# A change to a kernel

A Trainium2 kernel in raw Bass. Each change is traced through the code before it is run; then its result is given, and at the end why.

## The inputs

From the reference program:

~~~python
D_MODEL = 1024
BATCH = 1
SEQ = 256
DEPTH = 4
DEC_BATCH = 1
DEC_SEQ = 1024
PAST_LEN = 512
GRID_W = 64
N_MIXERS = 3
N_A = (DEPTH + 2) // 3
N_B = (DEPTH + 1) // 3
N_C = DEPTH // 3
BRANCH = D_MODEL
HEAD_DIM = 64
N_HEADS = BRANCH // HEAD_DIM
KV_HEADS = 4
GROUPS = N_HEADS // KV_HEADS
MLA_Q_LORA = 384
MLA_KV_LORA = 256
MLA_NOPE = 64
MLA_ROPE = 32
MLA_V = HEAD_DIM
WINDOW = 128
Q_BLOCK = 128
ROPE_THETA = 10000.0
EPS = 1e-6
NEG_INF = -1e30
MLA_IN = MLA_Q_LORA + MLA_KV_LORA + MLA_ROPE + BRANCH
GQA_IN = N_HEADS * HEAD_DIM + 2 * KV_HEADS * HEAD_DIM + BRANCH
kernel_name = "hybrid_diffusion_prefix_mla_gqa_swa_step"
F32 = jnp.float32
_drawn_inputs = setup_inputs
def setup_inputs(seed: int = 0) -> dict:
    key = jax.random.key(seed)
    ks = jax.random.split(key, 26)
    nrm = jax.random.normal
    D = D_MODEL
    return {
        "x_prompt": nrm(ks[0], (BATCH, SEQ, D), F32),
        "x_sample": nrm(ks[1], (DEC_BATCH, DEC_SEQ, D), F32),
        "cache_mla_ckv": nrm(ks[2], (DEC_BATCH, N_A, PAST_LEN, MLA_KV_LORA), F32),
        "cache_mla_kpe": nrm(ks[3], (DEC_BATCH, N_A, PAST_LEN, MLA_ROPE), F32),
        "cache_gqa_k": nrm(ks[4], (DEC_BATCH, N_B, PAST_LEN, KV_HEADS, HEAD_DIM), F32),
        "cache_gqa_v": nrm(ks[5], (DEC_BATCH, N_B, PAST_LEN, KV_HEADS, HEAD_DIM), F32),
        "cache_swa_k": nrm(ks[6], (DEC_BATCH, N_C, PAST_LEN, KV_HEADS, HEAD_DIM), F32),
        "cache_swa_v": nrm(ks[7], (DEC_BATCH, N_C, PAST_LEN, KV_HEADS, HEAD_DIM), F32),
        "c": nrm(ks[8], (DEC_BATCH, D), F32),
        "c_ctx": nrm(ks[9], (D,), F32),
        "norm_g": 1.0 + 0.1 * nrm(ks[10], (DEPTH, D), F32),
        "w_ada": 0.5 * D ** -0.5 * nrm(ks[11], (DEPTH, D, 3 * D), F32),
        "b_ada": 0.01 * nrm(ks[12], (DEPTH, 3 * D), F32),
        "w_out": BRANCH ** -0.5 * nrm(ks[13], (DEPTH, BRANCH, D), F32),
        "mla_w_in": D ** -0.5 * nrm(ks[14], (N_A, D, MLA_IN), F32),
        "mla_q_norm": 1.0 + 0.1 * nrm(ks[15], (N_A, MLA_Q_LORA), F32),
        "mla_w_uq": MLA_Q_LORA ** -0.5 * nrm(ks[16], (N_A, MLA_Q_LORA, N_HEADS * (MLA_NOPE + MLA_ROPE)), F32),
        "mla_kv_norm": 1.0 + 0.1 * nrm(ks[17], (N_A, MLA_KV_LORA), F32),
        "mla_w_ukv": MLA_KV_LORA ** -0.5 * nrm(ks[18], (N_A, MLA_KV_LORA, N_HEADS * (MLA_NOPE + MLA_V)), F32),
        "gqa_w_in": D ** -0.5 * nrm(ks[19], (N_B, D, GQA_IN), F32),
        "gqa_q_norm": 1.0 + 0.1 * nrm(ks[20], (N_B, HEAD_DIM), F32),
        "gqa_k_norm": 1.0 + 0.1 * nrm(ks[21], (N_B, HEAD_DIM), F32),
        "swa_w_in": D ** -0.5 * nrm(ks[22], (N_C, D, GQA_IN), F32),
        "swa_sink": nrm(ks[23], (N_C, N_HEADS), F32),
        "final_norm_g": 1.0 + 0.1 * nrm(ks[24], (D,), F32),
    }
def setup_inputs(seed=0):
    import zlib
    import numpy as np
    out = dict(_drawn_inputs(seed))
    spreads = {}
    factors = {'cache_mla_ckv': 8.0,
     'cache_mla_kpe': 8.0,
     'cache_gqa_k': 8.0,
     'cache_gqa_v': 8.0,
     'cache_swa_k': 6.772,
     'cache_swa_v': 5.69,
     'b_ada': 4.088,
     'mla_q_norm': 8.0,
     'gqa_q_norm': 8.0,
     'swa_sink': 8.0}
    for name, (base, spread) in spreads.items():
        noise = np.random.default_rng([zlib.crc32(name.encode()), seed]).standard_normal(out[name].shape)
        drawn = base * np.exp(spread * noise) if base else spread * noise
        out[name] = __import__('jax').numpy.asarray(drawn.astype(out[name].dtype))
    for name, factor in factors.items():
        out[name] = (out[name] * factor).astype(out[name].dtype)
    return out
~~~

## The kernel

This version passes the check below. Parts that the changes do not touch are left out, as marked.

~~~python
from contextlib import ExitStack
import numpy as np
import concourse.bass as bass
from concourse import mybir
ALU = mybir.AluOpType
ACT = mybir.ActivationFunctionType
AX = mybir.AxisListType
F32 = mybir.dt.float32
F16 = mybir.dt.float16
P = 128
BANK = 512
D = 1024
KD = D // P
LAT, CTX, PAST = 1024, 256, 512
TOK = LAT + CTX
KEYS = PAST + TOK
NKT = KEYS // P
HEADS, KVH, HD = 16, 4, 64
QLORA, KVLORA, ROPE = 384, 256, 32
MLA_QK = HD + ROPE
# ... lines 21 to 24 left out
MAX_UNIT = 16.0
# ... lines 26 to 33 left out
        self.base = 0
    def done(self, n):
        self.base += n
def above_zero(value):
    return not isinstance(value, int) or value > 0
def peeled(eng, n, body):
    body(0, True, n == 1)
    if n > 3:
        with eng.Fori(1, n - 1) as i:
            body(i, False, False)
    else:
        for i in range(1, n - 1):
            body(i, False, False)
    if n > 1:
        body(n - 1, False, True)
def at(i, n=1):
    return slice(i, i + n) if isinstance(i, int) else bass.ds(i, n)
class Program:
    def __init__(self, nc, I, O):
        self.nc, self.I, self.O = nc, I, O
# ... lines 54 to 56 left out
        sb = lambda name, shape, dt: self.top.enter_context(nc.sbuf_tensor(name, shape, dt))
# ... lines 58 to 65 left out
        self.par = sb("params", [P, DEPTH * KD + KD + DEPTH * 24 + 2 * 3 + 2 * 2 + 4 + 16], F32)
        self.sc = sb("silu_c", [P, KD, 2], F32)
        self.ada = sb("ada", [P, 2, 24, 2], F32)
# ... lines 69 to 88 left out
        sb = lambda name, shape, dt: stack.enter_context(self.nc.sbuf_tensor(f"{name}_{n}", shape, dt))
# ... lines 90 to 127 left out
    def start(self, nxt, CK, cache):
        nc, I, S = self.nc, self.I, self.sem
        stack, sb, bank = self.phase()
# ... lines 131 to 134 left out
        s_row, s_ev = S("ada_row"), S("ada_row_taken")
# ... lines 136 to 144 left out
        own = sb("ada_w", [P, 2, 3, KD, P], F32)
# ... lines 146 to 165 left out
        NC = len(TOK_CHUNKS)
        parts = [(c, k) for c in range(NC) for k in range(KD)]
# ... lines 168 to 172 left out
        with nc.Block() as block:
# ... lines 174 to 195 left out
            def _(act):
# ... lines 197 to 218 left out
                for n in range(NC * KD):
                    k, cols, made, gain, shift = place(n)
# ... lines 221 to 282 left out
            def _(dve):
# ... lines 284 to 304 left out
                def product(n):
                    k, cols, made, gain, shift = place(n)
# ... lines 307 to 309 left out
                def low(n):
                    k, cols, made, gain, shift = place(n)
# ... lines 312 to 381 left out
    def out_norm(self, layer, nxt=(), kind=None, CK=None, cache=None):
        nc, I, S = self.nc, self.I, self.sem
        final = kind is None
        stack, sb, bank = self.phase()
# ... lines 386 to 398 left out
        s_whi, s_wlo, s_z, s_ev = S("w_hi"), S("w_lo"), S("z_ready"), S("z_taken")
# ... lines 400 to 405 left out
        NC = len(TOK_CHUNKS)
        done, bank_of, last_in = (0, KD), [], {}
# ... lines 408 to 690 left out
    def project(self, T, KT, weights, rhs, chunks, ring_n, groups, slots, nxt, v_weights=None, begun=False):
        nc = self.nc
        N = chunks[-1][0] + chunks[-1][1]
        stack, sb, bank = self.phase()
        S = self.sem
# ... lines 696 to 726 left out
        s_whi, s_wlo, s_z, s_ev = S("w_hi"), S("w_lo"), S("z_ready"), S("z_taken")
# ... lines 728 to 745 left out
        turn = 0
        for g in groups:
            g["last"] = g["tiles"][-1]
            for t in g["tiles"]:
                owner[t] = g
            if "gate" in g:
                slot = g["last"] % ring_n
# ... lines 753 to 759 left out
            turn = g["s3"] = max(turn, g["s2b"] + (1 if nrm or rope else 0))
# ... lines 761 to 766 left out
                cum["add"] += len(g["tiles"]) - 1
# ... lines 768 to 1007 left out
        s_zn.done(sum(1 for g in posts if g.get("norm") and g.get("rope")))
# ... lines 1009 to 1016 left out
    def values(self, KT, W, lhs, first_kt, cache, new_v, kind, Q, K, pro=None):
        nc = self.nc
        stack, sb, bank = self.phase()
        S = self.sem
# ... lines 1021 to 1042 left out
        with nc.Block() as block:
# ... lines 1044 to 1064 left out
            def _(act):
# ... lines 1066 to 1072 left out
                for n in range(made):
                    kt = first_kt + n
# ... lines 1075 to 1088 left out
            def _(dve):
# ... lines 1090 to 1096 left out
                for n in range(made):
                    kt = first_kt + n
# ... lines 1099 to 1135 left out
    def middle(self, layer_n, CQ, CK, Q, K, pro):
        nc, I = self.nc, self.I
        stack, sb, bank = self.phase()
        S = self.sem
        ROPES, NOPES, KEYT = 4, 8, 8
        SLOTS, DEPTH_W, LANDING, BATCH = 5, 4, 4, 5
        uq, uk, uv = I["mla_uq"][layer_n], I["mla_uk"][layer_n], I["mla_uv"][layer_n]
        QK_, KK_ = QLORA // P, KVLORA // P
# ... lines 1144 to 1160 left out
        units = [(t, kind, j, c0, n) for t, (kind, j) in enumerate(tiles) for c0, n in columns_of[kind]]
# ... lines 1162 to 1173 left out
        for w, t in enumerate(weighted):
            kind, j = tiles[t]
            src = {"rope": uq[j % 12], "nope": uq[(4 + j) % 12], "key": uk[j]}[kind]
            nk = KK_ if kind == "key" else QK_
            after = done_with[weighted[w - DEPTH_W]] if w >= DEPTH_W else 0
            turn = weighted[w - DEPTH_W] + 1 if w >= DEPTH_W else -1
# ... lines 1180 to 1215 left out
        s_whi, s_wlo, s_z, s_ev = S("w_hi"), S("w_lo"), S("z_ready"), S("z_taken")
# ... lines 1217 to 1248 left out
        with nc.Block() as block:
            @block.sync
            def _(sp):
                def load(n):
                    if above_zero(n - LANDING + 1):
                        sp.wait_ge(s_wlo.h, s_wlo.base + n - LANDING + 1)
                    _, _, src, _, nk, _, _ = pieces[n]
# ... lines 1256 to 1292 left out
            def _(act):
                pro["act_first"](act)
                def split_hi(n):
                    _, _, _, dst, nk, after, _ = pieces[n]
# ... lines 1297 to 1301 left out
                for t in range(-1, NT):
# ... lines 1303 to 1309 left out
                    for u in of_tile[t]:
# ... lines 1311 to 1324 left out
                        elif kind == "value":
                            act.activation(staged[batch_of(j) % 2][:, :, 0, j % BATCH], src.rearrange("p (h d) -> p h d", d=HD),
                                           ACT.Copy, scale=1.0 / W_SCALE).then_inc(s_hi.h, 1)
# ... lines 1328 to 1341 left out
            def _(dve):
                pro["dve_first"](dve)
                def split_lo(n):
                    _, _, _, dst, nk, after, _ = pieces[n]
# ... lines 1346 to 1350 left out
                for t in range(-1, NT):
# ... lines 1352 to 1356 left out
                    for u in of_tile[t]:
# ... lines 1358 to 1362 left out
                        if kind == "value":
                            out = staged[batch_of(j) % 2][:, :, :, j % BATCH]
                            dve.scalar_tensor_tensor(out[:, :, 1], src.rearrange("p (h d) -> p h d", d=HD), 1.0 / W_SCALE,
                                                     out[:, :, 0], ALU.mult, ALU.subtract).then_inc(s_lo.h, 1)
# ... lines 1367 to 1379 left out
                    if t in turns_cos:
# ... lines 1381 to 1383 left out
                        dve.wait_ge(s_ev.h, s_ev.base + evicted[done_with[2 * g + 1]])
                        dve.tensor_tensor(ob[:, 0], z[:, 2 * g], self.cos[:], ALU.mult)
                        dve.tensor_tensor(ob[:, 1], z[:, 2 * g + 1], self.cos[:], ALU.mult).then_inc(s_d.h, 1)
                    if t in turns_sin:
# ... lines 1388 to 1391 left out
                        dve.tensor_tensor(y, z[:, 2 * g], self.sin[:], ALU.mult).then_inc(s_d.h, 1)
                    if t in turns_sum:
# ... lines 1394 to 1396 left out
                        dve.tensor_tensor(ob[:, 1], ob[:, 1], y, ALU.add).then_inc(s_st2.h, 1)
# ... lines 1398 to 1400 left out
            def _(pool):
                self.wait_gates(pool)
                pool.memset(K[MLA_QK:MLA_QK + 1, :, 1, :], MAX_UNIT).then_inc(s_row.h, 1)
# ... lines 1404 to 1407 left out
            def _(pe):
                for u, (t, kind, j, c0, n) in enumerate(units):
# ... lines 1410 to 1415 left out
                    if u >= 3:
                        if units[u - 3][1] == "rope":
                            pe.wait_ge(s_ev.h, s_ev.base + evicted[u - 2])
                        else:
                            pe.wait_ge(s_lo.h, s_lo.base + split[u - 2])
                    for h0 in range(0, n, BANK):
                        hn = min(BANK, n - h0)
                        cols = slice(c0 + h0, c0 + h0 + hn)
# ... lines 1424 to 1448 left out
    def wait_gates(self, eng):
        for sem, stored in self.gates_out:
            eng.wait_ge(sem.h, stored)
# ... lines 1452 to 1459 left out
        for dst, src in moves:
# ... lines 1461 to 1464 left out
        for dst, src in ((Q[:, h % 3, 0], q), (Q[0:HD, h % 3, 1], q[0:HD])):
# ... lines 1466 to 1469 left out
        for dst, src in ((K[0:HD, kv % 2, 0], k[0:HD]), (K[HD:P, kv % 2, 0], k[0:HD]), (K[0:HD, kv % 2, 1], k[HD:P])):
            sp.dma_start(dst, src).then_inc(s_lk.h, 16)
    def attention(self, kind, Q, K, ada_layer, nxt, make_values, v_home=None, o_home=None):
        nc = self.nc
        S = self.sem
        stack, sb, bank = self.phase()
        mla, swa = kind == 0, kind == 2
        scale = (MLA_QK if mla else HD) ** -0.5
        mrow = MLA_QK if mla else HD
        wide = 3 * P + KD * 32
        VC = 2 * HD + 1
        if v_home is None:
            V = sb("v_lo_hi_one", [P, 2, NKT, VC + 1], F16)
# ... lines 1483 to 1489 stand in the diff
            rows = self.cos[:, 0:3 * P]
            sc32 = self.cos[:, 3 * P:3 * P + KD * 32].rearrange("p (k m) -> p k m", k=KD)
            A = self.ada[:, ada_layer % 2]
            ada_bias = self.par[:, self.off_b + 24 * ada_layer:self.off_b + 24 * (ada_layer + 1)]
        if swa:
            sink = self.par[:, self.par.shape[1] - 16:]
            es32 = sb("exp_sink", [P, 3, 3, 4], F32)
            sink_raw = sb("sink_raw", [P, HEADS], F32)
# ... lines 1498 to 1501 left out
        units = [(0, 512), (512, 512), (LAT, CTX)]
# ... lines 1503 to 1525 left out
        NS = len(steps)
        last_of = {u: max(j for j, s in enumerate(steps) if s[0] == u) for u in range(3)}
        def maxima_of(u):
            q0, nq = units[u]
            found = []
            for t in range(nq // P):
                if u == 2:
                    found.append(("max", u, t, 0, PAST + LAT, CTX, []))
                elif not swa:
                    found += [("max", u, t, c, c * 512, 512, []) for c in range(3)]
                else:
                    i = q0 // P + t
                    lo, hi = max(i - 1, 0), min(i + 1, LAT // P - 1)
                    masks = ([(0, 1)] if lo == i - 1 else []) + ([((hi - lo) * P, 0)] if hi == i + 1 else [])
                    found += [("max", u, t, 0, 0, PAST, []), ("max", u, t, 1, PAST + lo * P, (hi - lo + 1) * P, masks)]
            return found
        first_of = {u: min(j for j, s in enumerate(steps) if s[0] == u) for u in range(3)}
# ... lines 1543 to 1560 stand in the diff
                made = [(0, e) for e in own[j]] + [(1, e) for e in ahead[j]]
                if j in out_step[b]:
                    made.append((0, ("out", out_step[b][j])))
# ... lines 1564 to 1570 stand in the diff
        ring = [(b, n) for b in range(2) for n in range(len(stream[b]))]
        ring += [None] * (-len(ring) % R)
        place = {bn: n for n, bn in enumerate(ring) if bn}
        before_all = [e for step in ahead for e in step]
# ... lines 1575 to 1577 left out
        def items(b, j, last):
            if last and b == 1:
                return [n for n in at_step[b][j] if stream[b][n][0] == 0 and stream[b][n][1][0] != "out"]
            return at_step[b][j]
        def entry_bank(i, b, n):
            if isinstance(i, int) and i < 0:
                return MB[sum(d for d, e in stream[b][:n]) % 2]
# ... lines 1585 to 1593 stand in the diff
                return so_far(p + P2, on_pool) - so_far(P2 - 1, on_pool)
            return sum(((q % NS) in pooled) == on_pool for q in range(p + 1))
        def wait_lo(eng, i, p):
            on_pool = (p % P2) % NS in pooled
            s = s_pp if on_pool else s_pl
            eng.wait_ge(s.h, s.base + i * so_far(P2 - 1, on_pool) + so_far(p, on_pool))
# ... lines 1600 to 1603 left out
        s_row, s_sc, s_p32, s_ph, s_pl, s_av = (S("ones_beside_v"), S("scores"), S("p_f32"), S("p_hi"), S("p_lo"), S("pv"))
        s_me, s_red, s_m4, s_neg, s_mr = S("max_entry"), S("max_part"), S("max_row"), S("neg_max"), S("m_in_q")
        s_ev, s_den, s_rd, s_on = S("o_taken"), S("den_sink"), S("rden"), S("o_normed")
        s_tr, s_og, s_oh, s_ol = S("o_turned"), S("o_gated"), S("o_hi"), S("o_lo")
        s_es, s_raw = S("exp_sink"), S("sink_raw")
# ... lines 1609 to 1617 left out
        def wait_head(pe, pair, b):
            h = pair * 2 + b
            if mla:
                pe.wait_ge(s_ld[b].h, s_ld[b].base + pair * 64 + 96)
            else:
# ... lines 1623 to 1633 stand in the diff
            sp.dma_start(V[:, b, :, 0:HD], src[:, 1]).then_inc(s_lv[b].h, 16)
        def load_ada(sp, group, b):
            if ada:
                src = self.I["w_ada"][at(group + ada_layer * KD), :, :, b * (KD // 2):(b + 1) * (KD // 2)]
                sp.dma_start(aw[:, b], src.rearrange("a p r k m -> (a p) r k m")).then_inc(s_la[b].h, 16)
        def load_gate(sp, tile):
            sp.dma_start(G[:], self.GS[at(tile)].rearrange("a p n -> (a p) n")).then_inc(s_lg.h, 16)
# ... lines 1641 to 1653 left out
        def take_ada(dve, mb, group):
            out = A[:, at(group * 3, 3), :]
            dve.tensor_tensor(out, mb[:, 0:6].rearrange("p (r c) -> p r c", r=3),
                              ada_bias[:, at(group * 3, 3)].unsqueeze(2).to_broadcast([P, 3, 2]), ALU.add
                              ).then_inc(s_at.h, 1)
        def wait_bank(pe, i, b, n):
            if isinstance(i, int) and i < 0:
                earlier = [m for m in range(n) if stream[b][m][0] == 1]
                if len(earlier) >= 2:
                    wait_taken(pe, i, b, earlier[-2])
                return
            m = place[b, n]
            while True:
                m -= R
# ... lines 1668 to 1674 stand in the diff
                    return
        def wait_taken(pe, i, b, n):
            e = stream[b][n][1]
            if e[0] == "out":
                u = e[1]
                pair = i if u == 0 else i - 1
                if not above_zero(pair + 1):
                    return False
                pe.wait_ge(s_og.h, s_og.base + pair * 3 + u + 1)
# ... lines 1684 to 1690 stand in the diff
            elif hb == 1:
                pe.wait_ge(s_ar.h, s_ar.base + pair + 1)
            elif above_zero(pair):
                pe.wait_ge(s_at.h, s_at.base + pair)
            else:
                return False
            return True
# ... lines 1698 to 1703 left out
        def gate_out(dve, mb, pair, u):
# ... lines 1705 to 1709 left out
            dve.tensor_tensor(og[:, q0:q0 + nq], mb[:, 0:nq], G[:, q0:q0 + nq], ALU.mult).then_inc(s_og.h, 1)
# ... lines 1711 to 1718 left out
        def emit_entry(pe, i, b, n):
            mb = entry_bank(i, b, n)
# ... lines 1721 to 1728 left out
            hd, k = pair * 2 + hb, order.index(e)
# ... lines 1730 to 1732 left out
            if e[0] == "max":
                _, u, t, c, k0, nk, masks = e
# ... lines 1735 to 1755 left out
            else:
                u = e[1]
                r = mb.bitcast(F16)
                pe.wait_ge(s_neg.h, s_neg.base + hd * 3 + nturn[k] + 1)
# ... lines 1760 to 1763 left out
        def take_entry(dve, i, b, n):
            e = stream[b][n][1]
            if e[0] == "out":
                pair = i if e[1] == 0 else i - 1
                if above_zero(pair + 1):
                    gate_out(dve, entry_bank(i, b, n), pair, e[1])
                return
            pair, hb = head_of(i, b, n)
            hd, k = pair * 2 + hb, order.index(e)
            if e[0] == "ada" and hb == 0 and above_zero(pair):
                dve.wait_ge(s_me.h, s_me.base + hd * NE + k + 1)
                take_ada(dve, entry_bank(i, b, n), pair - 1)
            if e[0] == "ada" and hb == 1:
                if above_zero(pair):
                    dve.wait_ge(s_at.h, s_at.base + pair)
                dve.wait_ge(s_me.h, s_me.base + hd * NE + k + 1)
                dve.tensor_copy(rows, entry_bank(i, b, n)[:, 0:3 * P]).then_inc(s_ar.h, 1)
            if e[0] != "max":
                return
            _, u, t, c, k0, nk, masks = e
            o = turn_order[u]
            par = (3 * hb + o) % 2
            dve.wait_ge(s_me.h, s_me.base + hd * NE + k + 1)
# ... lines 1787 to 1805 stand in the diff
                return
            pair, hb = head_of(i, b, n)
            hd, k = pair * 2 + hb, order.index(e)
            u = e[1]
            q0, nq = units[u]
            o, nt = turn_order[u], nq // P
            r = entry_bank(i, b, n).bitcast(F16)
            act.wait_ge(s_me.h, s_me.base + hd * NE + k + 1)
            act.activation(Q[mrow:mrow + 1, q_slot(hd, hb), 0 if mla else 1, q0:q0 + nq], r[0:1, 0:nq], ACT.Copy
                           ).then_inc(s_mr.h, 1)
            if swa:
                act.wait_ge(s_neg.h, s_neg.base + hd * 3 + o + 1)
                if above_zero(hd - 2):
                    act.wait_ge(s_rd.h, s_rd.base + (hd - 3) * 3 + u + 1)
                act.activation(es32[:, hd % 3, u, 0:nt], negm[:, (3 * hb + o) % 2, 0:nt], ACT.Exp, scale=scale * MAX_UNIT,
                               bias=sink[:, at(hd)]).then_inc(s_es.h, 1)
        def values_first(pool):
            pool.memset(negm[:], 0.0).then_inc(s_nz.h, 1)
            pool.memset(V[:, :, :, 2 * HD:], 1.0).then_inc(s_row.h, 1)
        def maxima_first(dve):
            if swa:
                self.wait_gates(dve)
                dve.tensor_scalar(sink_raw[:], sink, 1.0 / scale, None, ALU.mult).then_inc(s_raw.h, 1)
# ... lines 1829 to 1831 left out
        before = [n for n, (d, e) in enumerate(stream[1]) if d == 1]
# ... lines 1833 to 1839 left out
        halves = [slice(0, KD // 2), slice(KD // 2, KD)]
        landing = [sb(f"next_w_f32_{n}", [P, KD // 2, P], F32)[:] for n in range(2 if swa else 1)]
        if not swa:
# ... lines 1843 to 1849 stand in the diff
        rd = sb("recip_den", [P, 2, 4], F32)
        if o_home is None:
            o_n = sb("o_normed", [P, TOK // P, P], F32)
# ... lines 1853 to 1858 left out
        with nc.Block() as block:
            @block.sync
            def _(sp):
# ... lines 1862 to 1864 left out
                def body(i, first, last):
                    for j in range(2):
                        if last and j == 1:
                            continue
                        h = i * 2 + j
                        kv = (i + j) // 2
                        if above_zero(h * NS):
                            sp.wait_ge(s_sc.h, s_sc.base + h * NS)
                        if mla:
                            if not (first and j == 0):
                                self.load_qk(sp, Q, K, h + 1, 1 - j)
                        else:
                            if h + 2 < HEADS:
                                self.load_q(sp, Q, h + 2)
                            if h % 4 == 1 and h + 3 < HEADS:
                                self.load_k(sp, K, h // 4 + 1)
                        if above_zero(h * NS):
                            sp.wait_ge(s_av.h, s_av.base + h * NS)
                        load_v(sp, h + 1, kv, 1 - j)
                        load_ada(sp, i + j, 1 - j)
                        if j == 0 and not first:
                            sp.wait_ge(s_og.h, s_og.base + i * 3)
                            load_gate(sp, i)
                pairs_of_heads(sp, body)
                for b in range(3):
                    if not mla:
                        sp.wait_ge(s_lq[b].h, s_lq[b].base + 32 * len(range(b, HEADS, 3)))
                for b in range(2):
                    if mla:
                        sp.wait_ge(s_ld[b].h, s_ld[b].base + 64 * NB + 32)
                    else:
                        sp.wait_ge(s_lk[b].h, s_lk[b].base + 48 * (KVH // 2))
                    sp.wait_ge(s_lv[b].h, s_lv[b].base + 32 * NB)
                    if ada:
                        sp.wait_ge(s_la[b].h, s_la[b].base + 16 * NB)
                sp.wait_ge(s_lg.h, s_lg.base + 16 * NB)
            @block.tensor
            def _(pe):
                def pv(i, p):
                    q = p % P2
                    b = q // NS
                    u, blocks, cols = steps[q % NS]
                    g = i * P2 + p
                    un = 3 * b + u - (6 if p < 0 else 0)
                    wait_lo(pe, i, p)
                    first = q % NS == first_of[u]
                    if not above_zero(g):
                        pe.wait_ge(s_row.h, s_row.base + 1)
                    if first and u == 0:
                        pe.wait_ge(s_lv[b].h, s_lv[b].base + i * 32 + 32)
                    if first and above_zero(i * 6 + un):
                        pe.wait_ge(s_ev.h, s_ev.base + i * 6 + un)
                    fresh = first
                    for kt, q0, nq, off, _ in blocks:
                        for j in range(nq // P):
# ... lines 1920 to 1935 stand in the diff
                            g = i * P2 + p
                            todo = items(b, p % NS, last)
                            if p % NS == first_of[u]:
                                pe.wait_ge(s_mr.h, s_mr.base + (i * 2 + b) * 3 + turn_order[u] + 1)
                            if above_zero(g - 1):
                                pe.wait_ge(s_ph.h, s_ph.base + g - 1)
                            for n, (kt, q0, nq, off, masks) in enumerate(blocks):
                                dst = SB[p % 2][:, off // BANK, off % BANK:off % BANK + nq]
                                ops = pairs(i * 2 + b, b, slice(kt * P, (kt + 1) * P), slice(q0, q0 + nq))
                                for m, (lhs, rhs) in enumerate(ops):
                                    scored = pe.matmul(dst, lhs, rhs, start=(m == 0),
                                                       stop=(m == len(ops) - 1),
                                                       skip_group_check=swa)
                                for m, (mo, which) in enumerate(masks):
                                    scored = pe.matmul(SB[p % 2][:, mo // BANK, mo % BANK:mo % BANK + P], negi,
                                                       mask_below if which else mask_above, start=False,
                                                       stop=True, skip_group_check=True)
                                if n == 0:
                                    for k in todo[:1]:
                                        emit_entry(pe, i, b, k)
# ... lines 1956 to 1968 stand in the diff
                                turn_out(pe, MB[0], NB - 1, 0)
                pairs_of_heads(pe, body)
                if ada:
# ... lines 1972 to 1974 left out
                pe.wait_ge(s_ph.h, s_ph.base + HEADS * NS)
                for u in range(2):
                    q0, nq = units[u]
                    if u == 1:
                        pe.wait_ge(s_og.h, s_og.base + 3 * NB - 2)
# ... lines 1980 to 1986 left out
                            pe.matmul(bank[0][:, u], self.w0[:, 0, a, k], self.H[:, h, k, q0:q0 + nq],
                                      start=(k == 0 and m == 0), stop=(k == KD - 1 and m == 2))
            @block.scalar
# ... lines 1990 to 2031 stand in the diff
                    u = steps[q % NS][0]
                    if q % NS != last_of[u]:
                        return
                    un = 3 * (q // NS) + u - (6 if e < 0 else 0)
                    b = q // NS
                    nt = units[u][1] // P
# ... lines 2038 to 2065 stand in the diff
                        if last and NS <= p < P2 and out_step[1].get(p % NS) == 0:
                            gate_out(dve, MB[0], NB - 1, 0)
                    if first:
                        self.next_lo(dve, nx)
                pairs_of_heads(dve, body)
                if ada:
                    dve.wait_ge(s_me.h, s_me.base + HEADS * NE + 1)
                    take_ada(dve, MB[1], KD - 1)
                    dve.wait_ge(s_at.h, s_at.base + KD)
                    dve.scalar_tensor_tensor(A[:, KD:2 * KD, :], A[:, KD:2 * KD, :], 1.0,
                                             self.norm_g(ada_layer).unsqueeze(2).to_broadcast([P, KD, 2]),
                                             ALU.add, ALU.mult).then_inc(s_fin.h, 1)
# ... lines 2078 to 2080 left out
            def _(pool):
# ... lines 2082 to 2086 left out
                def norm(i, un):
                    b, u = (un // 3) % 2, un % 3
                    q0, nq = units[u]
                    nt, n = nq // P, i * 6 + un
                    pool.wait_ge(s_ev.h, s_ev.base + n + 1)
                    pool.wait_ge(s_rd.h, s_rd.base + n + 1)
                    if b == 0 and above_zero(i):
                        pool.wait_ge(s_tr.h, s_tr.base + i * 3 + u - 2)
# ... lines 2095 to 2124 stand in the diff
        for b in range(2):
            if mla:
                s_ld[b].done(64 * NB + 32)
# ... lines 2128 to 2131 left out
        for b in range(3):
            if not mla:
                s_lq[b].done(32 * len(range(b, HEADS, 3)))
        G_ = HEADS * NS
        for s in (s_sc, s_p32, s_ph, s_av):
            s.done(G_)
# ... lines 2138 to 2144 stand in the diff
            s.done(3 * NB)
        s_ol.done(3 * NB + 3)
        if swa:
            for s in (s_es, s_den):
# ... lines 2149 to 2156 left out
def build(nc, I, O):
# ... lines 2158 to 2161 left out
    for layer, kind in enumerate(KINDS):
        n = seen[kind]
        seen[kind] += 1
        own = ExitStack()
        def head_slots():
            return (own.enter_context(nc.sbuf_tensor(f"q_slots_{layer}", [P, 2 if kind == 0 else 3, 2, TOK], F16)),
                    own.enter_context(nc.sbuf_tensor(f"k_slots_{layer}", [P, 2, 2, KEYS], F16)))
# ... lines 2169 to 2261 left out
def kernel(**inputs):
# ... lines 2263 to 2266 left out
    ins = {}
# ... lines 2268 to 2297 left out
    for name in ("gqa", "swa"):
        w = a[f"{name}_w_in"][0]
        q, k, v, gate = np.split(w, [D, D + KVH * HD, D + 2 * KVH * HD], axis=1)
        cols = []
# ... lines 2302 to 2318 left out
    I = {k: nc.dram_tensor("in_" + k, v.shape, F32, kind="ExternalInput").ap() for k, v in ins.items()}
# ... lines 2320 to 2333 left out
~~~

## The check

Each version is built for the chip and then run in the instruction-level simulator with its race detector on. The run must end, and the outputs must be finite and agree with the reference within bounds. A version can fail by a data race, a semaphore race, a deadlock, NaN or inf, wrong values, a read of memory that it has not written, or a refusal by the build. The simulator fills memory that was never written with NaN and refuses most reads of bytes that still belong to an earlier tile.

## Change 1, to the kernel above

~~~diff
--- before.py
+++ after.py
@@ -1483,7 +1483,6 @@
         else:
             V = v_home[:].rearrange("p s k n -> p (s k n)")[:, 0:2 * NKT * (VC + 1)].rearrange("p (b t c) -> p b t c", b=2, c=VC + 1)
         mx = sb("max_parts", [P, 3, 4, 3], F32)
-        m4 = sb("max_rows", [P, 3, 4], F32)
         negm = sb("neg_max", [P, 2, P + 4], F16)
         ada = ada_layer is not None
         if ada:
@@ -1543,18 +1542,18 @@
         a_, b_, c_ = maxima_of(0), maxima_of(1), maxima_of(2)
         turn = lambda u: ("turn", u)
         parts = {0: 2 if swa else 3, 1: 2 if swa else 3, 2: 1}
-        out_step = [{3: 1, 4: 2}, {8: 0}] if swa else [{5: 1, 6: 2}, {10: 0}]
+        out_step = [{4: 1, 5: 2}, {8: 0}] if swa else [{5: 1, 6: 2}, {11: 0}]
         mod = [("ada",)] if ada else []
         if swa:
-            own = [b_[4:6], b_[6:8] + c_[:1], c_[1:] + [turn(1)], [turn(2)], [], [], [], [], []]
-            ahead = [[], [], a_[:1], a_[1:2], a_[2:4], a_[4:7], a_[7:] + b_[:1], [turn(0)] + b_[1:3], mod + b_[3:4]]
+            own = [b_[4:6], b_[6:8] + c_[:1], c_[1:], [turn(1)], [turn(2)], [], [], [], []]
+            ahead = [[], [], a_[:1], a_[1:2], a_[2:3], a_[3:5], a_[5:], b_[:3], [turn(0)] + b_[3:4] + mod]
         else:
-            own = [b_[5:7], b_[7:9] + c_[:1], c_[1:] + b_[9:11], b_[11:] + [turn(2)], [turn(1)]] + [[]] * 8
-            ahead = [[]] * 4 + [a_[:2], a_[2:4], a_[4:6], a_[6:8], a_[8:10], a_[10:] + b_[:1], mod + b_[1:2],
-                                [turn(0)] + b_[2:3], b_[3:5]]
+            own = [b_[5:7], b_[7:9] + c_[:1], c_[1:] + b_[9:11], b_[11:], [turn(2)], [turn(1)]] + [[]] * 7
+            ahead = [[]] * 4 + [a_[:2], a_[2:3], a_[3:5], a_[5:7], a_[7:9], a_[9:11], a_[11:] + b_[:2], mod + b_[2:3],
+                                [turn(0)] + b_[3:5]]
         order = [e for step in ahead for e in step] + [e for step in own for e in step]
         NE = len(order)
-        NM = NE - 3 - ada
+        NM = NE - 6 - ada
         stream, at_step = [[], []], [[], []]
         for b in range(2):
             for j in range(NS):
@@ -1564,7 +1563,8 @@
                 at_step[b].append(list(range(len(stream[b]), len(stream[b]) + len(made))))
                 stream[b] += made
         count = lambda k, which: sum(e[0] in which for e in order[:k])
-        nmax = [count(k, ("max",)) for k in range(NE + 1)]
+        last_max = [e for u in range(3) for e in maxima_of(u)[-1:]]
+        nmax = [sum(e[0] == "max" and e not in last_max for e in order[:k]) for k in range(NE + 1)]
         nturn = [count(k, ("turn",)) for k in range(NE + 1)]
         turns = [e[1] for e in order if e[0] == "turn"]
         turn_order = {u: n for n, u in enumerate(turns)}
@@ -1585,9 +1585,9 @@
             return MB[place[b, n] % R]
         P2 = 2 * NS
         NB = HEADS // 2
-        fours = next(n for n in range(P2) if (P2 - 4 * n) % 3 == 0)
-        slot = [p % 3 for p in range(P2 - 4 * fours)] + [p % 4 for p in range(4 * fours)]
-        back = [next(d for d in range(1, P2) if slot[p - d] == slot[p]) for p in range(P2)]
+        LAG = 3
+        def slot(i, p):
+            return (i * P2 + p) % 4
         pooled = [0, 2, 4, 6] if swa else [1, 3, 5, 7, 9, 11]
         def so_far(p, on_pool):
             if p < 0:
@@ -1623,11 +1623,8 @@
                 pe.wait_ge(s_lq[h % 3].h, s_lq[h % 3].base + 32 * (h // 3 + 1))
                 pe.wait_ge(s_lk[h // 4 % 2].h, s_lk[h // 4 % 2].base + 48 * (h // 8 + 1))
         def pairs_of_heads(eng, body):
-            if mla:
-                peeled(eng, NB, body)
-            else:
-                for i in range(NB):
-                    body(i, i == 0, i == NB - 1)
+            for i in range(NB):
+                body(i, i == 0, i == NB - 1)
         def load_v(sp, h, kv, b):
             src = self.VS[at(h if mla else kv)].rearrange("a p s t c -> (a p) s t c")
             sp.dma_start(V[:, b, :, HD:2 * HD], src[:, 0]).then_inc(s_lv[b].h, 16)
@@ -1668,7 +1665,8 @@
                 if m < 0:
                     m, i = m + len(ring), i - 1
                 if isinstance(i, int) and i < 0:
-                    pe.wait_ge(s_red.h, s_red.base + sum(e[0] == "max" for e in before_all))
+                    pe.wait_ge(s_red.h, s_red.base + nmax[len(before_all)])
+                    pe.wait_ge(s_neg.h, s_neg.base + 1)
                     pe.wait_ge(s_mr.h, s_mr.base + sum(e[0] == "turn" for e in before_all))
                     return
                 if ring[m] is not None and wait_taken(pe, i, *ring[m]):
@@ -1684,7 +1682,9 @@
                 return True
             pair, hb = head_of(i, b, n)
             hd, k = pair * 2 + hb, order.index(e)
-            if e[0] == "max":
+            if e in last_max:
+                pe.wait_ge(s_neg.h, s_neg.base + hd * 3 + turn_order[e[1]] + 1)
+            elif e[0] == "max":
                 pe.wait_ge(s_red.h, s_red.base + hd * NM + nmax[k + 1])
             elif e[0] == "turn":
                 pe.wait_ge(s_mr.h, s_mr.base + hd * 3 + nturn[k + 1])
@@ -1787,19 +1787,24 @@
             nt = units[u][1] // P
             if not above_zero(hd):
                 dve.wait_ge(s_nz.h, s_nz.base + 1)
-            dve.tensor_reduce(mx[:, o, t, c:c + 1], entry_bank(i, b, n)[:, 0:nk], AX.X, ALU.max).then_inc(s_red.h, 1)
-            if t == nt - 1 and c == parts[u] - 1:
-                dve.wait_ge(s_red.h, s_red.base + hd * NM + nmax[k + 1])
-                dve.tensor_reduce(m4[:, o, 0:nt], mx[:, o, 0:nt, 0:parts[u]], AX.X, ALU.max).then_inc(s_m4.h, 1)
-                dve.wait_ge(s_m4.h, s_m4.base + hd * 3 + o + 1)
-                if swa:
-                    if above_zero(hd * 3 + o - 1):
-                        dve.wait_ge(s_es.h, s_es.base + hd * 3 + o - 1)
-                    dve.tensor_scalar(negm[:, par, 0:nt], m4[:, o, 0:nt], sink_raw[:, at(hd)], -1.0 / MAX_UNIT,
-                                      ALU.max, ALU.mult).then_inc(s_neg.h, 1)
-                else:
-                    dve.tensor_scalar(negm[:, par, 0:nt], m4[:, o, 0:nt], -1.0 / MAX_UNIT, None, ALU.mult
-                                      ).then_inc(s_neg.h, 1)
+            mb = entry_bank(i, b, n)
+            found = dve.tensor_reduce(mx[:, o, t, c:c + 1], mb[:, 0:nk], AX.X, ALU.max)
+            if e not in last_max:
+                found.then_inc(s_red.h, 1)
+                return
+            found.then_inc(s_m4.h, 1)
+            dve.wait_ge(s_red.h, s_red.base + hd * NM + nmax[k])
+            dve.wait_ge(s_m4.h, s_m4.base + hd * 6 + 2 * o + 1)
+            dve.tensor_reduce(mb[:, 0:nt], mx[:, o, 0:nt, 0:parts[u]], AX.X, ALU.max).then_inc(s_m4.h, 1)
+            dve.wait_ge(s_m4.h, s_m4.base + hd * 6 + 2 * o + 2)
+            if swa:
+                if above_zero(hd * 3 + o - 1):
+                    dve.wait_ge(s_es.h, s_es.base + hd * 3 + o - 1)
+                dve.tensor_scalar(negm[:, par, 0:nt], mb[:, 0:nt], sink_raw[:, at(hd)], -1.0 / MAX_UNIT,
+                                  ALU.max, ALU.mult).then_inc(s_neg.h, 1)
+            else:
+                dve.tensor_scalar(negm[:, par, 0:nt], mb[:, 0:nt], -1.0 / MAX_UNIT, None, ALU.mult
+                                  ).then_inc(s_neg.h, 1)
         def copy_rows(act, i, b, n):
             e = stream[b][n][1]
             if e[0] != "turn":
@@ -1843,7 +1848,7 @@
             landing.append(self.cos[:, wide:wide + KD // 2 * P].rearrange("p (k m) -> p k m", m=P))
         nx += [(landing[n], nxt[1][:, k], self.w0[:, 1, :, k]) for n, k in enumerate(halves)]
         G = sb("gate_rows", [P, TOK], F32)
-        p32 = sb("p_f32", [P, 2, 1024], F32)
+        p32 = sb("p_f32", [P, 3, 1024], F32)
         ph = sb("p_hi", [P, 4, 1024], F16)
         pl = sb("p_lo", [P, 4, 1024], F16)
         o_raw = sb("o_den", [P, 2, 4, HD + 1], F32)
@@ -1920,16 +1925,16 @@
                             t = (q0 - units[u][0]) // P + j
                             o = OB[:, t * (HD + 1):(t + 1) * (HD + 1)]
                             sel = slice(off + j * P, off + j * P + P)
-                            pe.matmul(o, ph[:, slot[q], sel], V[:, b, kt, HD:VC], start=fresh, stop=False,
+                            pe.matmul(o, ph[:, slot(i, p), sel], V[:, b, kt, HD:VC], start=fresh, stop=False,
                                       skip_group_check=True)
                             fresh = False
-                            pe.matmul(o[:, 0:HD], ph[:, slot[q], sel], V[:, b, kt, 0:HD], start=False, stop=False,
+                            pe.matmul(o[:, 0:HD], ph[:, slot(i, p), sel], V[:, b, kt, 0:HD], start=False, stop=False,
                                       skip_group_check=True)
-                            ins = pe.matmul(o, pl[:, slot[q], sel], V[:, b, kt, HD:VC], start=False, stop=True,
+                            ins = pe.matmul(o, pl[:, slot(i, p), sel], V[:, b, kt, HD:VC], start=False, stop=True,
                                             skip_group_check=True)
                     ins.then_inc(s_av.h, 1)
                 def body(i, first, last):
-                    for p in range(P2 + 2):
+                    for p in range(P2 + LAG):
                         if p < P2:
                             b = p // NS
                             u, blocks, cols = steps[p % NS]
@@ -1956,13 +1961,14 @@
                             scored.then_inc(s_sc.h, 1)
                             for k in todo[1:2]:
                                 emit_entry(pe, i, b, k)
-                        if (p >= 2 or not first) and (p < P2 or last):
-                            pv(i, p - 2)
+                        if (p >= LAG or not first) and (p < P2 or last):
+                            pv(i, p - LAG)
                         if p < P2:
                             for k in todo[2:]:
                                 emit_entry(pe, i, b, k)
                             if last and b == 1 and p % NS in out_step[1] and out_step[1][p % NS] == 0:
                                 pe.wait_ge(s_red.h, s_red.base + HEADS * NM)
+                                pe.wait_ge(s_neg.h, s_neg.base + 3 * HEADS)
                                 pe.wait_ge(s_mr.h, s_mr.base + 3 * HEADS)
                                 if ada:
                                     pe.wait_ge(s_ar.h, s_ar.base + KD)
@@ -1990,42 +1996,42 @@
             def _(act):
                 act.preload_act_table_set(ORDER_SET)
                 def take_o(i, p):
-                    q = (p - 2) % P2
+                    q = (p - LAG) % P2
                     u = steps[q % NS][0]
                     if q % NS == last_of[u]:
-                        un = 3 * (q // NS) + u - (6 if p < 2 else 0)
+                        un = 3 * (q // NS) + u - (6 if p < LAG else 0)
                         nt = units[u][1] // P
-                        act.wait_ge(s_av.h, s_av.base + i * P2 + p - 1)
+                        act.wait_ge(s_av.h, s_av.base + i * P2 + p - LAG + 1)
                         if above_zero(i * 6 + un - 1):
                             act.wait_ge(s_on.h, s_on.base + i * 6 + un - 1)
                         act.activation(o_raw[:, un % 2, 0:nt].rearrange("p t c -> p (t c)"), OB[:, 0:nt * (HD + 1)],
                                        ACT.Copy).then_inc(s_ev.h, 1)
                 def body(i, first, last):
-                    for p in range(P2 + (2 if last else 0)):
+                    for p in range(P2 + (LAG if last else 0)):
                         if p < P2:
                             b = p // NS
                             cols = steps[p % NS][2]
                             g = i * P2 + p
                             src = SB[p % 2][:].rearrange("p b n -> p (b n)")[:, 0:cols]
+                            for k in items(b, p % NS, last):
+                                copy_rows(act, i, b, k)
                             act.wait_ge(s_sc.h, s_sc.base + g + 1)
-                            if above_zero(g - 1):
-                                wait_lo(act, i, p - 2)
-                            act.activation(p32[:, p % 2, 0:cols], src, ACT.Exp, scale=scale).then_inc(s_p32.h, 1)
-                        if p >= 2 or not first:
+                            if above_zero(g - 2):
+                                wait_lo(act, i, p - 3)
+                            act.activation(p32[:, g % 3, 0:cols], src, ACT.Exp, scale=scale).then_inc(s_p32.h, 1)
+                        if p >= LAG or not first:
                             take_o(i, p)
                         if p < P2:
-                            if above_zero(g - back[p] + 1):
-                                act.wait_ge(s_av.h, s_av.base + g - back[p] + 1)
-                            act.activation(ph[:, slot[p], 0:cols], src, ACT.Exp, scale=scale).then_inc(s_ph.h, 1)
-                            for k in items(b, p % NS, last):
-                                copy_rows(act, i, b, k)
+                            if above_zero(g - 3):
+                                act.wait_ge(s_av.h, s_av.base + g - 3)
+                            act.activation(ph[:, slot(i, p), 0:cols], src, ACT.Exp, scale=scale).then_inc(s_ph.h, 1)
                     if first:
                         self.next_hi(act, nx)
                 pairs_of_heads(act, body)
             @block.vector
             def _(dve):
                 def inverse(i, p, first):
-                    e = p - 3
+                    e = p - LAG - 1
                     if e < 0 and first:
                         return
                     q = e % P2
@@ -2038,28 +2044,25 @@
                     dve.wait_ge(s_ev.h, s_ev.base + i * 6 + un + 1)
                     den = o_raw[:, un % 2, 0:nt, HD]
                     if swa:
-                        hd = i * 2 + b - (2 if e < 0 else 0)
-                        dve.wait_ge(s_es.h, s_es.base + hd * 3 + turn_order[u] + 1)
-                        dve.tensor_tensor(rd[:, un % 2, 0:nt], den, es32[:, hd % 3, u, 0:nt], ALU.add
-                                          ).then_inc(s_den.h, 1)
                         dve.wait_ge(s_den.h, s_den.base + i * 6 + un + 1)
-                        den = rd[:, un % 2, 0:nt]
                     dve.reciprocal(rd[:, un % 2, 0:nt], den).then_inc(s_rd.h, 1)
                 def body(i, first, last):
-                    for p in range(P2 + (3 if last else 0)):
+                    for p in range(P2 + (LAG + 1 if last else 0)):
                         b = p // NS
                         found = items(b, p % NS, last) if p < P2 else []
-                        for k in found[:2]:
+                        for k in found[:1]:
                             take_entry(dve, i, b, k)
                         if p <= P2 and not (first and p == 0) and (p - 1) % P2 % NS not in pooled:
                             q = (p - 1) % P2
                             cols = steps[q % NS][2]
                             g = i * P2 + p - 1
                             dve.wait_ge(s_ph.h, s_ph.base + g + 1)
-                            if above_zero(g - back[q] + 1):
-                                dve.wait_ge(s_av.h, s_av.base + g - back[q] + 1)
-                            dve.tensor_tensor(pl[:, slot[q], 0:cols], p32[:, q % 2, 0:cols], ph[:, slot[q], 0:cols],
+                            if above_zero(g - 3):
+                                dve.wait_ge(s_av.h, s_av.base + g - 3)
+                            dve.tensor_tensor(pl[:, g % 4, 0:cols], p32[:, g % 3, 0:cols], ph[:, g % 4, 0:cols],
                                               ALU.subtract).then_inc(s_pl.h, 1)
+                        for k in found[1:2]:
+                            take_entry(dve, i, b, k)
                         inverse(i, p, first)
                         for k in found[2:]:
                             take_entry(dve, i, b, k)
@@ -2095,30 +2098,44 @@
                     pool.tensor_tensor(o_n[:, q0 // P:q0 // P + nt, HD * b:HD * b + HD], o_raw[:, un % 2, 0:nt, 0:HD],
                                        rd[:, un % 2, 0:nt].unsqueeze(2).to_broadcast([P, nt, HD]), ALU.mult
                                        ).then_inc(s_on.h, 1)
+                def add_sink(i, un):
+                    if not swa:
+                        return
+                    b, u = (un // 3) % 2, un % 3
+                    hd, nt = i * 2 + un // 3, units[u][1] // P
+                    den = o_raw[:, un % 2, 0:nt, HD]
+                    pool.wait_ge(s_ev.h, s_ev.base + i * 6 + un + 1)
+                    pool.wait_ge(s_es.h, s_es.base + hd * 3 + turn_order[u] + 1)
+                    pool.tensor_tensor(den, den, es32[:, hd % 3, u, 0:nt], ALU.add).then_inc(s_den.h, 1)
                 def p_lo(i, p):
                     g = i * P2 + p
                     cols = steps[p % NS][2]
                     pool.wait_ge(s_ph.h, s_ph.base + g + 1)
-                    if above_zero(g - back[p] + 1):
-                        pool.wait_ge(s_av.h, s_av.base + g - back[p] + 1)
-                    pool.tensor_tensor(pl[:, slot[p], 0:cols], p32[:, p % 2, 0:cols], ph[:, slot[p], 0:cols],
+                    if above_zero(g - 3):
+                        pool.wait_ge(s_av.h, s_av.base + g - 3)
+                    pool.tensor_tensor(pl[:, g % 4, 0:cols], p32[:, g % 3, 0:cols], ph[:, g % 4, 0:cols],
                                        ALU.subtract).then_inc(s_pp.h, 1)
                 def body(i, first, last):
                     for b in range(2):
                         for j in range(NS):
+                            for u in range(3):
+                                done = last_of[u] + LAG
+                                un = 3 * b + u - 3 * (done // NS)
+                                if done % NS == j and (i or un >= 0):
+                                    add_sink(i, un)
+                                un = 3 * b + u - 3 * ((done + 1) // NS)
+                                if (done + 1) % NS == j and (i or un >= 0):
+                                    norm(i, un)
                             if j in pooled:
                                 p_lo(i, b * NS + j)
-                            if j in (1, 2) and not (first and b == 0):
-                                norm(i, 3 * b - 3 + j)
-                            if j == last_of[0] + 3:
-                                norm(i, 3 * b)
                             if b == 0 and not first and j in out_step[0]:
                                 split_out(pool, i - 1, out_step[0][j])
                         if b == 1:
                             split_out(pool, i, 0)
                     if last:
-                        norm(i, 4)
-                        norm(i, 5)
+                        for un in (4, 5):
+                            add_sink(i, un)
+                            norm(i, un)
                         split_out(pool, i, 1)
                         split_out(pool, i, 2)
                 pairs_of_heads(pool, body)
@@ -2138,7 +2155,7 @@
         s_pl.done(NB * so_far(P2 - 1, False))
         s_pp.done(NB * so_far(P2 - 1, True))
         s_row.done(1); s_nz.done(1); s_me.done(HEADS * NE); s_red.done(HEADS * NM)
-        s_m4.done(3 * HEADS)
+        s_m4.done(6 * HEADS)
         for s in (s_neg, s_mr, s_ev, s_rd, s_on):
             s.done(3 * HEADS)
         for s in (s_tr, s_og, s_oh):
~~~

### Trace

**Step 1. Hunks in order.**
- `m4` goes. `out_step`, `own` and `ahead` are rescheduled, and `NM` becomes `NE - 6 - ada`.
- `last_max` is new, and `nmax` skips those entries.
- `slot(i, p)` is `g % 4`, `LAG = 3`, and `back` goes.
- `pairs_of_heads` always unrolls.
- `wait_bank`, `wait_taken` and the last-pair wait gain `s_neg`.
- `take_entry` reduces into `mb` (PSUM) and `s_m4` counts six per head.
- `p32` has three slots.
- PV, `take_o`, `inverse` and `norm` move with the lag, and `copy_rows` goes first in the ACT step.
- The sink add moves from Vector to Pool as `add_sink`.

**Step 2. Shapes of the schedule.** `NS` is the list length: SWA 9, otherwise 6 + 7 = 13, so `P2` is 18 or 26. The `steps` lines are left out. The old calls `norm(i, 3 * b - 3 + j)` at j = 1, 2 followed take and inverse at +2 and +3, so units 1 and 2 end at NS-2 and NS-1. With 1024-column steps, MLA/GQA starts are 0, 6, 12 and ends 5, 11, 12. For SWA, starts 0, 4, 8 and ends 3, 7, 8 are inferred.

**Step 3. Are all entries still made once?** SWA: a 0 | 1 | 2 | 3:5 | 5:, b :3 | 3 | 4:6 | 6:8, c 0 | 1. Others: a :2 | 2 | 3:5 | 5:7 | 7:9 | 9:11 | 11, b :2 | 2 | 3:5 | 5:7 | 7:9 | 9:11 | 11, and 4 + 9 = 13 ahead lists. Nothing is lost or doubled. Three turns and three last maxima leave `NE - 6 - ada` plain maxima, which is `NM`.

**Step 4. Slot arithmetic.** P write g replaces g-4. ACT, Vector and Pool wait `s_av >= g - 3`, and g-4's PV makes the count exactly g-3. For g = 4 that is 1; for g < 4 nothing is replaced. `p32[:, g % 3]` replaces g-3, under `if above_zero(g - 2): wait_lo(act, i, p - 3)`. At g = 3 it waits for lo 0; at i = 1, p = 0 it waits for lo of step P2-3, which `so_far`'s negative branch counts. PV reads `slot(i, p)` with negative p: i = 1, p = -3, P2 = 18 gives 15 % 4 = 3, the slot written at g = 15. Score banks follow `p % 2`, and P2 is even. All consistent.

**Step 5. Does the lag close a cycle?** At step g ACT needs score g, lo g-3 and PV g-4. PE runs PV g-4 in step g-1, before score g. Lo g-4 comes from ph g-4, either in Vector step g-3 or Pool step g-4. PE's score g needs ph g-2. PV of a new unit at PE step e+4 waits `s_ev` from ACT step e+3, which needs PV e from PE step e+3. Every edge points backwards.

**Step 6. Could `copy_rows` before the `s_sc` wait hang?** It waits for a turn issued in the same PE step. Every turn is now index 0, issued after block 0, while that PE step needs `s_ph >= g - 1` and, where a unit starts, an earlier turn's `s_mr`, which ACT's earlier steps gave. The turn needs `s_neg`: SWA b7 is in step 1 and turn(1) in step 3; c1 in 2, turn(2) in 4; a7 in 6, turn(0) in 8. Others: c1 2 → turn(2) 4, b11 3 → turn(1) 5, a11 10 → turn(0) 12. Each precedes its unit's first score (4, 8, next 0; 12, 6, next 0). No circle appears.

**Step 7. PSUM scratch.** `dve.tensor_reduce(mb[:, 0:nt], mx[...])` writes fp32 to PSUM, which the Trainium skill's PSUM page allows VectorE with 4-byte dtypes. The following `tensor_scalar` has one PSUM tensor; `sink_raw` is a pointer scalar from SBUF, so the one-PSUM-input limit holds. Is `mb` overwritten while its first reduce still reads it? `s_m4` at `hd * 6 + 2 * o + 1` stands between, and `+ 2` stands before the read back. Can PE retake the bank early? `if e in last_max: pe.wait_ge(s_neg.h, ...)` waits for the `tensor_scalar` itself. Same-engine read-after-write needs a semaphore, by the VectorE page, and each one is there.

**Step 8. Counts of those semaphores.** Turn order is 0, 2, 1 (others) or 0, 1, 2 (SWA); last maxima arrive a11, c1, b11 or a7, b7, c1, matching `o`. `nmax[k]` counts earlier plain maxima, all of which have already incremented. In SWA step 2, c1 (own) precedes a0 (ahead), so heads do not mix in `s_red`. `s_m4.done(6 * HEADS)` fits two per turn.

**Step 9. Prelude and tail banks.** Prelude maxima contain only unit 0's last one, so `s_neg.base + 1` suffices with `nmax[len(before_all)]`. The tail's MB[0] adds `s_neg` 3 * HEADS, after turn steps 4 and 5. An ada entry at SWA step 8, index 2, in the prelude returns False for pair 0; its own wait covered the bank's former reader.

**Step 10. negm reuse.** Parity slot n replaces n-2. SWA keeps the `s_es` wait. Without it, Vector's `s_me` wait on the last maximum stands later in PE order than turn n-2: b11 in step 3 follows turn(0) in step 12 before; next a11 follows turn(2) in 4. The TensorE page says matmuls complete in order, which closes it.

**Step 11. Pool schedule.** SWA: `done` = 6, 10, 11, so adds fall at j = 6, 1, 2 and norms at 7, 2, 3. Others: adds (no-ops) at 8, 1, 2, norms at 9, 2, 3. For i = 1, b = 0, j = 1: un = -2, unit 1, hd = 2 + (-1) = 1, slot -2 % 2 = 0, equal to absolute 4. At i = 0, b = 0 negative units are skipped; the tail does 4 and 5. Outputs at 4, 5, 8 (or 5, 6, 11) follow their norms.

**Step 12. Does Pool meet Vector in a cycle?** Pool j = 2 waits `s_rd` from Vector step 2's `inverse`, whose `s_den` came from Pool j = 1. Then `add_sink` unit 2 waits ACT step 2's `take_o`, which depends on Vector's lo 8 from step 0, not Pool's lo 2. At j = 6, `add_sink` precedes `p_lo(6)`; ACT step 6 needs lo 3, a Vector one. It resolves.

**Step 13. Denominators in place.** `add_sink` waits `s_ev` and `s_es`, then writes o_raw column HD. SWA's reciprocal waits `s_den`; Pool's norm waits `s_rd`. ACT refills slot un only after `s_on >= i * 6 + un - 1`. `es32` is rewritten after `s_rd` of head hd-3, which follows its add through `s_den`. The index i*6+un equals hd*3+u.

**Step 14. Bank waits inside a step.** Vector now places lo between entries 0 and 1. If the ring holds two banks, SWA step 8: turn(0) needs b1, taken in Vector step 7 before `inverse`; b3 needs b2, after an inverse fed by Pool j = 6. On the same reading, SWA step 6: a6 needs output 2's `s_og`, Vector step 5. On the same reading, GQA/MLA step 5: turn(1) needs a0, step 4. All lie in earlier steps.

**Step 15. Unrolling and space.** `i` is now always an int, accepted by `at`, `above_zero` and `i or un >= 0`. `p32` grows 4096 bytes per partition; `m4` frees 48. The total cannot be formed from the printed buffers.

**Step 16. Forecast.** No cycle, stale read or miscount was found. The riskiest new access is the maxima scratch in `mb`; `wait_taken`'s `s_neg` wait closes it. What remains is SBUF room and unseen lines. A pass is expected.

Verdict before the run: it passes the check (chance of passing: 80 in 100).

### Result

The version failed with a data race.

~~~text
PsumBankConflict: PSUM bank conflict (core 0): PE WRITE(bank2) and the earlier Activation READ(bank2) both use PSUM bank 4, partitions 0-31, and nothing orders them: the earlier instruction is Activation instruction #230 and engine PE is only synchronized with Activation instructions through #227.
Prior Instruction I-11530 : ACT Activation wait:S[s_max_entry]>=30 out=[dt.float16@q_slots_0_set+492032:[[5120, 1], [1, 512]]] in=[dt.float16@bank2_set:[[2048, 1], [1, 512]], 0, 1, 0] func=ActivationFunctionType.Copy  update:S[s_m_in_q]++1
Current Instruction I-3656 :  PE Matmult wait:S[s_neg_max]>=3 out=[dt.float16@bank2_set:[[2048, 128], [1, 128]]] in=[dt.float16@const_f16_set:[[640, 128], [1, 128]], dt.float16@neg_max_3_set:[[264, 128], [1, 128]]] start_tensor_calc=True stop_tensor_calc=True is_transpose=True tile_size=(128, 128) tile_position=(0, 0) 
~~~

## Trying a fix

Activation #230 copies head 0's `turn(1)` from bank2 after `s_max_entry` >= 30. PE's conflicting transpose, waiting `s_neg_max` >= 3, produces that same turn. With `NE` = 30, `hd * NE + k + 1` assumes all 30 own entries precede head 1's. PE now issues `turn(2)`, two head-1 maxima in step 4, then `turn(1)` in step 5, so 30 arrives early. The rescheduled `own`/`ahead` lists set this off; moving `copy_rows` before `s_sc` removed the cover. SWA interleaves likewise, and there head 1's first maximum waits for a later entry. One repair is to count in stream order, for both maxima and turns. The last head also drops its ahead entries, yet `wait_bank` can likely wait for one; it must look farther back. Local thresholds keep the new schedule.

~~~diff
--- before.py
+++ after.py
@@ -1683,4 +1683,6 @@
             pair, hb = head_of(i, b, n)
             hd, k = pair * 2 + hb, order.index(e)
+            if hd == HEADS:
+                return False
             if e in last_max:
                 pe.wait_ge(s_neg.h, s_neg.base + hd * 3 + turn_order[e[1]] + 1)
@@ -1762,4 +1764,12 @@
             skipped = ada and hb == 0 and not above_zero(pair) and k and order[k - 1][0] == "ada"
             ins.then_inc(s_me.h, 2 if skipped else 1)
+        def entries_through(i, b, n):
+            made = [d for d, e in stream[b][:n + 1] if e[0] != "out"]
+            if i < 0:
+                return sum(made)
+            s = i * 2 + b
+            if s == HEADS - 1:
+                made = [d for d in made if d == 0]
+            return len(before_all) + s * NE + len(made)
         def take_entry(dve, i, b, n):
             e = stream[b][n][1]
@@ -1784,5 +1794,5 @@
             o = turn_order[u]
             par = (3 * hb + o) % 2
-            dve.wait_ge(s_me.h, s_me.base + hd * NE + k + 1)
+            dve.wait_ge(s_me.h, s_me.base + entries_through(i, b, n))
             nt = units[u][1] // P
             if not above_zero(hd):
@@ -1816,5 +1826,5 @@
             o, nt = turn_order[u], nq // P
             r = entry_bank(i, b, n).bitcast(F16)
-            act.wait_ge(s_me.h, s_me.base + hd * NE + k + 1)
+            act.wait_ge(s_me.h, s_me.base + entries_through(i, b, n))
             act.activation(Q[mrow:mrow + 1, q_slot(hd, hb), 0 if mla else 1, q0:q0 + nq], r[0:1, 0:nq], ACT.Copy
                            ).then_inc(s_mr.h, 1)
~~~

Each maximum and turn now waits for its own PE increment, including interleaved and final-head entries. Ada entries follow every own entry, so their old thresholds remain exact. Returning False for the absent head 16 makes the bank search reach an emitted reader. No buffer or increment total changes. The main risks are the left-out prelude and head mapping, and another hazard or circular wait that the early stop hid. A pass is more likely than not. Chance of passing: 72 in 100.

The patched version passed the check.

The run confirms that per-entry thresholds remove the conflict; the patched version was not run on a chip. The patch cures the fault: each reader waits for its own entry, and the schedule and early `copy_rows` stay, so nothing is given up. The `hd == HEADS` guard was not tested alone, and its need rests on a guess at the left-out ring length. The unchanged ada thresholds already match PE's order.

## Why change 1 failed

A counting wait names an entry only if its threshold is that entry's place in the order PE emits them. `order` puts a head's `ahead` and `own` entries before the next head's, and the thresholds taken from it are exact only where the emission does so too. Before the change, MLA and GQA kept that order; in SWA the `s_sc` wait likely covered turn(2). A chip would be harmed: ACT could copy the bank's earlier contents as maxima, and the PSUM page says a TensorE write against a ScalarE read of one bank and quadrant raises `PSUM_COLLISION` and spoils the read.

The trace in hindsight. Step 8 is true as far as it goes but too narrow. It asked whether heads mix only for `s_red`. The same question was never put to `s_me`, whose wait guards every copy. Step 6 checked that each turn comes late enough after its last maximum and before its first score. Its sentence "It waits for a turn issued in the same PE step" is false for turn(1), and in SWA for turn(2) too: the wait is a count, and the other head's entries issued earlier were not counted. It examined the move of `copy_rows` only for a hang. Step 16's statement that no miscount was found fell with it.

Its statement that no cycle was found is doubtful too. In SWA head 1's a0 is the 21st entry but waited for 23, which is a1. If the ring holds two banks, as step 14 takes it, a1 needs a0's bank, so PE waits for Vector and Vector for PE. Step 14 asked in which step each reader stands, not which count that reader waits for. No run reached this hang, and the patch's thresholds remove it.

The printed lists suffice: `own` reaches step 5 while `ahead` begins at step 4. SWA has the same slip, with `ahead` from step 2 and turns in steps 3 and 4; the failing run stopped in the first layer and did not show it.

Step 14 says that turn(1) needs a0 of the next head, but not what happens in the last head, where `items` drops that entry. If the ring is as step 14 takes it, `wait_taken` would wait for a reader that never comes. The patched version returns False there and looks farther back; no run showed that hang.

Step 9 looked at the ada entry only in SWA. In MLA and GQA it stands two entries before turn(0), so `wait_bank` gives turn(0) no wait in the prelude. Whether ada's own wait covers the bank's former reader there rests on left-out lines of `emit_entry`; the patched version, which leaves that code as it was, passed without a conflict.

To carry over. When a reschedule shifts entries that share one counting semaphore, list the producer's real issue order across the overlap of two heads and compare each entry's position with the value its reader waits for. If a reader also moves ahead of another wait, check whether that wait was covering a wrong count. Then repeat the listing for the last head, whose entries for a next head are not made.
